# A change to a kernel

A Trainium2 kernel in Tile for eight cores. Each change is traced through the code before it is run; then its result is given, and at the end why.

## The inputs

From the reference program:

~~~python
D_MODEL = 2048
BATCH = 1
SEQ = 512
DEPTH = 1
N_MIXERS = 4
N_HEADS = 16
HEAD_DIM = D_MODEL // N_HEADS
MLA_HEADS = 16
MLA_Q_LORA = 512
MLA_KV_LORA = 512
MLA_NOPE = 128
MLA_ROPE = 64
MLA_V = 128
ROPE_THETA = 10000.0
HGRN_EXPAND = 128
HGRN_HEADS = D_MODEL // HGRN_EXPAND
HGRN_KDIM = HGRN_EXPAND
HGRN_VDIM = D_MODEL // HGRN_HEADS
HGRN_CHUNK = 64
Q_BLOCK = 128
MOBA_BLOCK = 256
MOBA_TOPK = 3
MOBA_Q_CHUNK = 16
D_FF = 4 * D_MODEL
ALPHA = float((2 * DEPTH) ** 0.25)
BETA = float((8 * DEPTH) ** -0.25)
LN_EPS = 1e-5
RMS_EPS = 1e-6
N_MLA_LAYERS = len(range(0, DEPTH, N_MIXERS))
N_HGRN_LAYERS = len(range(1, DEPTH, N_MIXERS))
N_SB_LAYERS = len(range(2, DEPTH, N_MIXERS))
N_MOBA_LAYERS = len(range(3, DEPTH, N_MIXERS))
kernel_name = "hybrid_mla_hgrn2_stickbreak_moba_deepnorm"
F32 = jnp.float32
_drawn_inputs = setup_float32
def setup_float32(seed: int = 0) -> dict:
    key = jax.random.key(0)
    ks = jax.random.split(key, 20)
    def dense(k, shape, fan_in, scale=1.0):
        return jax.random.normal(k, shape, F32) * (scale * fan_in ** -0.5)
    def gain(k, shape):
        return 1.0 + 0.05 * jax.random.normal(k, shape, F32)
    D = D_MODEL
    mla_in_w = MLA_Q_LORA + MLA_KV_LORA + MLA_ROPE
    return {
        "x": jax.random.normal(ks[0], (BATCH, SEQ, D), F32),
        "mla_w_in": dense(ks[1], (N_MLA_LAYERS, D, mla_in_w), D),
        "mla_q_norm": gain(ks[2], (N_MLA_LAYERS, MLA_Q_LORA)),
        "mla_kv_norm": gain(ks[3], (N_MLA_LAYERS, MLA_KV_LORA)),
        "mla_w_uq": dense(ks[4], (N_MLA_LAYERS, MLA_Q_LORA, MLA_HEADS * (MLA_NOPE + MLA_ROPE)), MLA_Q_LORA),
        "mla_w_ukv": dense(ks[5], (N_MLA_LAYERS, MLA_KV_LORA, MLA_HEADS * (MLA_NOPE + MLA_V)), MLA_KV_LORA),
        "mla_w_o": dense(ks[6], (N_MLA_LAYERS, MLA_HEADS * MLA_V, D), MLA_HEADS * MLA_V, BETA),
        "hgrn_w_in": dense(ks[7], (N_HGRN_LAYERS, D, 4 * D), D),
        "hgrn_lb_logits": 0.1 * jax.random.normal(ks[8], (DEPTH, D), F32),
        "hgrn_o_norm": gain(ks[9], (N_HGRN_LAYERS, D)),
        "hgrn_w_o": dense(ks[10], (N_HGRN_LAYERS, D, D), D, BETA),
        "sb_w_in": dense(ks[11], (N_SB_LAYERS, D, 3 * D), D),
        "sb_w_o": dense(ks[12], (N_SB_LAYERS, D, D), D, BETA),
        "moba_w_in": dense(ks[13], (N_MOBA_LAYERS, D, 3 * D), D),
        "moba_w_o": dense(ks[14], (N_MOBA_LAYERS, D, D), D, BETA),
        "ln_g": gain(ks[15], (DEPTH, 2, D)),
        "ln_b": 0.02 * jax.random.normal(ks[16], (DEPTH, 2, D), F32),
        "mlp_w1": dense(ks[17], (DEPTH, D, D_FF), D),
        "mlp_w2": dense(ks[18], (DEPTH, D_FF, D), D_FF, BETA),
    }
def setup_float32(seed=0):
    import zlib
    import numpy as np
    out = dict(_drawn_inputs(seed))
    spreads = {}
    factors = {'mla_q_norm': 8.0, 'mla_kv_norm': 8.0}
    for name, (base, spread) in spreads.items():
        noise = np.random.default_rng([zlib.crc32(name.encode()), seed]).standard_normal(out[name].shape)
        drawn = base * np.exp(spread * noise) if base else spread * noise
        out[name] = __import__('jax').numpy.asarray(drawn.astype(out[name].dtype))
    for name, factor in factors.items():
        out[name] = (out[name] * factor).astype(out[name].dtype)
    return out
def setup_inputs():
    return {k: jnp.asarray(v).astype(jnp.bfloat16) for k, v in setup_float32(0).items()}
~~~

## The kernel

This version passes the check below.

~~~python
from functools import partial
import ml_dtypes
import numpy as np
import concourse.bass as bass
from concourse import mybir
BF = mybir.dt.bfloat16
F32 = mybir.dt.float32
F16 = mybir.dt.float16
ACT = mybir.ActivationFunctionType
ALU = mybir.AluOpType
AX = mybir.AxisListType
ET = mybir.EngineType
G8 = [list(range(8))]
ALPHA = float(2 ** 0.25)
LN_EPS = 1e-5
RMS_EPS = 1e-6
SCALE = float(192 ** -0.5)
CORES = ("core_a", "core_b", "hbm")
def input_shard_spec():
    return {
        "x": (None, "core_a", None),
        "mla_w_uq": (None, None, CORES),
        "mla_w_ukv": (None, None, CORES),
        "mla_w_o": (None, None, CORES),
        "mlp_w1": (None, None, CORES),
        "mlp_w2": (None, CORES, None),
    }
def rope_tables():
    inv = 1.0 / (10000.0 ** (np.arange(0, 64, 2, dtype=np.float32) / np.float32(64)))
    ang = np.arange(512, dtype=np.float32)[:, None] * inv[None, :].astype(np.float32)
    c, s = np.cos(ang).T, np.sin(ang).T
    return c, s
def kernel(tc, ins, outs):
    nc = tc.nc
    out = outs[0]
    x = ins["x"]
    nc.scalar.preload_act_table_set("natural_log_exp_and_others")
    with (
        tc.sbuf_pool(name="w", bufs=1) as wp,
        tc.sbuf_pool(name="t", bufs=2) as tp,
        tc.psum_pool(name="ps", bufs=8) as pp,
    ):
        def bank(dt=F32, n=512):
            return pp.tile([128, n], dt, name="bank", tag="bank")
        def sb(shape, dt, name, tag=None):
            return wp.tile(shape, dt, name=name, **({"tag": tag} if tag else {}))
        pid = nc.sync.partition_id()
        pid_dve = nc.vector.partition_id()
        quarter = pid % 4
        pr = np.arange(128)
        bf = ml_dtypes.bfloat16
        blk_np = ((pr[:, None] // 8 == pr[None, :] // 8) / 2048.0).astype(np.float32)
        sel8_np = (pr[None, :] % 8 == np.arange(8)[:, None]).astype(bf)
        rc, rs = rope_tables()
        tab_np = np.stack([rc, rs], 1).astype(np.float16)
        sign = np.where(pr // 32 % 2 == 0, 1.0, -1.0)
        rep_np = np.stack([np.eye(32)[:, pr % 32], np.eye(32)[:, pr % 32] * sign], 1).astype(np.float16)
        ktab_np = np.stack([a.reshape(2, 16, 2, 2, 128).transpose(4, 2, 0, 3, 1) for a in (rc, rs)], 1).reshape(128, 2, 2, 64).astype(np.float16)
        ones = sb([128, 128], BF, "ones")
        junk = sb([128, 512], BF, "junk")
        nc.vector.memset(junk[:], 0.0)
        nc.vector.memset(ones[:], 1.0)
        ident = sb([128, 128], BF, "ident")
        nc.gpsimd.affine_select(out=ident[:], in_=ones[:], compare_op=ALU.is_equal, fill=0.0, base=0, pattern=[[-1, 128]], channel_multiplier=1)
        permq = sb([128, 128], BF, "permq")
        iv, pv = (a[:].rearrange("p (a s j) -> p a s j", a=2, s=2) for a in (ident, permq))
        mask = sb([128, 128], BF, "mask")
        nc.gpsimd.affine_select(out=mask[:], in_=junk[:, 0:128], compare_op=ALU.is_ge, fill=-1e30, base=0, pattern=[[-1, 128]], channel_multiplier=1)
        xs = [sb([128, 2048], BF, f"x{t}", f"yb{t}") for t in range(2)]
        win = sb([128, 16, 256], BF, "win", "hid")
        wrope = sb([128, 16, 16], BF, "wrope")
        w_in = ins["mla_w_in"][0].rearrange("(k p) c -> p k c", p=128)
        tabd = nc.inline_tensor(tab_np)
        for t in range(2):
            nc.sync.dma_start(out=xs[t][:], in_=x[0, t * 128:(t + 1) * 128, :])
        for i in range(4):
            nc.sync.dma_start(out=win[:, 4 * i:4 * i + 4, :], in_=w_in[:, 4 * i:4 * i + 4, bass.ds(quarter * 256, 256)])
        vec = sb([40, 128], BF, "vec")
        vecO = sb([2, 128], BF, "vecO")
        rows = lambda a: a.rearrange("(k p) -> k p", p=128)
        nc.scalar.dma_start(out=vec[0:4, :], in_=rows(ins["mla_q_norm"][0]))
        nc.scalar.dma_start(out=vec[4:8, :], in_=rows(ins["mla_kv_norm"][0]))
        nc.scalar.dma_start(out=vec[8:24, :], in_=rows(ins["ln_g"][0, 0]))
        nc.scalar.dma_start(out=vec[24:40, :], in_=rows(ins["ln_b"][0, 0]))
        wuq = sb([128, 4, 384], BF, "wuq", "wuq")
        nc.sync.dma_start(out=wuq[:], in_=ins["mla_w_uq"][0].rearrange("(k p) c -> p k c", p=128))
        nc.sync.dma_start(out=wrope[:], in_=w_in[:, :, bass.ds(quarter * 16 + 1024, 16)])
        tab32 = sb([32, 2, 512], F16, "tab32", "obuf")
        nc.sync.dma_start(out=tab32[:], in_=tabd[:])
        ktab = sb([128, 2, 2, 64], F16, "ktab", "rowsT")
        ktabd = nc.inline_tensor(ktab_np)
        nc.sync.dma_start(out=ktab[:], in_=ktabd[:])
        wkv = sb([128, 4, 512], BF, "wkv", "wkv")
        nc.sync.dma_start(out=vecO[:], in_=rows(ins["ln_g"][0, 0])[bass.ds(pid * 2, 2), :])
        def const(shape, dt, name, arr, tag=None):
            t = sb(shape, dt, name, tag)
            d = nc.inline_tensor(arr, name=name + "_d")
            nc.gpsimd.dma_start(out=t[:], in_=d[:])
            return t
        sel8 = const([8, 128], BF, "sel8", sel8_np)
        gbs = sb([8, 4, 256], BF, "gbs")
        for i, n in enumerate(("ln_g", "ln_b")):
            nc.gpsimd.dma_start(out=gbs[:, i::2, :], in_=ins[n][0].rearrange("i (b f) -> b i f", b=8))
        rep = const([32, 2, 128], F16, "rep", rep_np)
        epsr = sb([128, 1], F32, "epsr")
        nc.vector.memset(epsr[:], RMS_EPS)
        epsl = sb([128, 1], F32, "epsl")
        nc.vector.memset(epsl[:], LN_EPS)
        big = sb([128, 4 * 2048], BF, "big")
        ag1 = [big[:, i * 2048:(i + 1) * 2048].bitcast(F16).rearrange("p (r f) -> p r f", r=8) for i in range(2)]
        krw = big[:, 4096:4352].bitcast(F16).rearrange("p (r f) -> p r f", r=8)
        xcT = sb([128, 2, 512], BF, "xcT")
        oT = [[sb([128, 8, 256], BF, f"oT{H}{h}") for h in range(2)] for H in range(2)]
        zTx = [sb([128, 8, 258], BF, f"zT0{c}") for c in range(2)]
        zT = [[a[:, :, 0:256] for a in zTx], [a[:] for a in oT[0]]]
        ob = [zT[t // 2][t % 2] for t in range(4)]
        rq = sb([128, 8, 2], F32, "rq")
        rx = [sb([128, 8, 4], F32, f"rx{H}") for H in range(2)]
        nN = oT[1][0][:, 0:4, :]
        shared = [big[:], xcT[:], rq[:]] + [b[:] for q in oT for b in q] + [a for a in zT[0]] + [b[:] for b in rx]
        wo = sb([128, 16, 256], BF, "wo")
        w1 = sb([128, 16, 1024], BF, "w1")
        w2 = sb([128, 8, 2048], BF, "w2")
        wor = ins["mla_w_o"][0].rearrange("(k p) c -> p k c", p=128)
        w1r = ins["mlp_w1"][0].rearrange("(k p) c -> p k c", p=128)
        w2r = ins["mlp_w2"][0].rearrange("(k p) c -> p k c", p=128)
        with (
            tc.collective(replica_groups=G8, shared_outs=shared, sems=32) as cc,
            tc.manual_schedule(engines={ET.PE, ET.Activation, ET.DVE, ET.Pool, ET.SP}),
        ):
            S = iter(cc.sems)
            def send(dst, src, how, **kw):
                s = next(S)
                inc = cc.remote_dma_broadcast_einops(dst, src, remote_sem=s, **how, **kw)
                return lambda: cc.wait_inc(s, inc, acquire=[dst])
            AG = {"repeat": "R p f -> S p R f"}
            arrive = {}
            def gate(dst, src):
                nc.vector.tensor_copy(dst, src)
            for i in range(2):
                nc.gpsimd.tensor_copy(pv[:, :, i], iv[:, :, 1 - i])
            krz = sb([128, 2, 512], F16, "krz")
            nc.gpsimd.memset(krz[:], 0.0)
            def warm(n):
                b = bank()
                for i in range(n):
                    nc.tensor.matmul(b[:], ones[:, 0:128], junk[:], start=True, stop=True)
            warm(7)
            gbx = sb([128, 4, 256], BF, "gbx")
            def gains2():
                for i in range(2):
                    b = bank()
                    nc.tensor.matmul(b[:], sel8[:], gbs[:, 2 * i:2 * i + 2, :].rearrange("p i f -> p (i f)"), start=True, stop=True)
                    nc.scalar.activation(gbx[:, 2 * i:2 * i + 2, :].rearrange("p i f -> p (i f)"), b[:], ACT.Copy, scale=ALPHA if i == 0 else 1.0)
            xT = sb([128, 16, 256], BF, "xT", "xT2")
            for t in range(2):
                for g in range(2):
                    b = bank(BF, 1024)
                    for i in range(8):
                        nc.tensor.transpose(b[:, i * 128:(i + 1) * 128], xs[t][:, (g * 8 + i) * 128:(g * 8 + i + 1) * 128], ident[:])
                    (nc.vector.tensor_copy if g == 0 else nc.scalar.copy)(
                        xT[:, g * 8:(g + 1) * 8, t * 128:(t + 1) * 128], b[:].rearrange("p (k c) -> p k c", k=8))
            bt = bank(BF, 1024)
            nc.tensor.transpose(bt[:, 0:40], vec[:], ident[0:40, 0:40])
            gv = sb([128, 42], F32, "gv")
            nc.vector.tensor_copy(gv[:, 0:40], bt[:, 0:40])
            for c in range(2):
                nc.vector.tensor_copy(zTx[c][:, :, 256:258].rearrange("p k i -> p i k"), gv[:, 8:40].rearrange("p (i k c) -> p c i k", i=2, c=2)[:, c])
            gains2()
            xo = sb([128, 16, 64], BF, "xo", "xo")
            nc.vector.tensor_copy(xo[:], xT[:, :, bass.ds((pid_dve % 4) * 64, 64)])
            p1 = sb([128, 2, 256], F16, "p1", "p1")
            gown = sb([128, 2], F32, "gown")
            nc.vector.tensor_copy(gown[:], gv[:, bass.ds((pid_dve % 4) * 2, 2)])
            sq = sb([128, 2, 256], BF, "sq", "sq")
            hps = [bank(), bank()]
            def mm1(c, ks):
                for k in ks:
                    nc.tensor.matmul(hps[c][:, 0:256], win[:, k, c * 128:(c + 1) * 128], xT[:, k, :], start=k == 0, stop=k == 15)
            def send_h(c):
                nc.scalar.activation(p1[:, c, :], hps[c][:, 0:256], ACT.Copy, scale=gown[:, c:c + 1])
                arrive["ag1", c] = send(ag1[c], p1[:, c, :], AG)
                nc.scalar.activation(sq[:, c, :], hps[c][:, 0:256], ACT.Square)
            mm1(0, range(0, 8))
            mm1(1, range(0, 4))
            mm1(0, range(8, 16))
            send_h(0)
            mm1(1, range(4, 16))
            send_h(1)
            b = bank()
            for t in range(2):
                for k in range(16):
                    nc.tensor.matmul(b[:, t * 16:(t + 1) * 16], xT[:, k, t * 128:(t + 1) * 128], wrope[:, k, :], start=k == 0, stop=k == 15)
            krp = sb([128, 32], F16, "krp")
            nc.vector.tensor_copy(krp[:], b[:, 0:32])
            arrive["kr"] = send(krw, krp[:], AG)
            for i in range(2):
                nc.gpsimd.tensor_copy(wkv[:, i, 0:1], junk[:, 0:1])
                nc.sync.dma_start(out=wkv[:, i::2, :], in_=ins["mla_w_ukv"][0].rearrange("(k p) c -> p k c", p=128)[:, i::2, :])
            tab = sb([128, 2, 512], F16, "tab", "tab")
            tb = []
            for i in range(2):
                tb.append(bank())
                nc.tensor.matmul(tb[i][:], rep[:, i, :], tab32[:, i, :], start=True, stop=True)
            b = bank()
            for t in range(2):
                for c in range(2):
                    nc.tensor.matmul(b[:, t:t + 1], sq[:, c, t * 128:(t + 1) * 128], ones[:, 0:1], start=c == 0, stop=c == 1)
            ssq = sb([128, 2], F32, "ssq")
            nc.vector.tensor_copy(ssq[:], b[:, 0:2])
            arrive["ssq"] = send(rq[:], ssq[:], AG)
            nc.scalar.copy(tab[:, 0, :], tb[0][:])
            nc.vector.tensor_copy(tab[:, 1, :], tb[1][:])
            def load_w1(ch, i):
                sl = (slice(None), slice(8 * i, 8 * i + 8), slice(ch * 512, ch * 512 + 512))
                nc.sync.dma_start(out=w1[sl], in_=w1r[sl])
            nc.gpsimd.tensor_copy(wo[:, 0, 0:1], junk[:, 0:1])
            for i in range(2):
                nc.sync.dma_start(out=wo[:, 8 * i:8 * i + 8, :], in_=wor[:, 8 * i:8 * i + 8, :])
            wq4 = wuq[:].rearrange("p k (h c) -> p k h c", h=2)
            wqr = sb([128, 4, 2, 64], BF, "wqr")
            nc.vector.tensor_copy(wqr[:], wq4[:, :, :, 128:192])
            bt = bank(BF, 1024)
            nc.tensor.transpose(bt[:, 0:2], vecO[:], ident[0:2, 0:2])
            nc.vector.tensor_copy(gv[:, 40:42], bt[:, 0:2])
            lora = lambda br, k, H: ag1[k % 2][:, H * 4 + br * 2 + k // 2, 0:256]
            qn = sb([128, 2, 512], F16, "qn")
            kn = sb([128, 2, 512], F16, "kn")
            qr = sb([128, 512], F16, "qr")
            vv = sb([128, 4, 256], F16, "vv")
            rst = sb([128, 2, 2, 2], F32, "rst")
            rsq = sb([128, 2, 2], F32, "rsq")
            cols = lambda H: slice(H * 256, H * 256 + 256)
            def token_scales():
                s8 = tp.tile([128, 4, 2], F32, name="s8")
                nc.vector.tensor_tensor(s8[:], rq[:, 0:8:2, :], rq[:, 1:8:2, :], ALU.add)
                nc.scalar.activation(s8[:], s8[:], ACT.Ln, bias=epsr[:], scale=1.0 / 512)
                nc.scalar.activation(rst[:].rearrange("p a b t -> p (a b) t"), s8[:], ACT.Exp, scale=-0.5)
                nc.vector.tensor_scalar(rsq[:], rst[:, :, 0, :], SCALE, None, ALU.mult)
            banks = {}
            def group(key, lhs, rhs, ks):
                if key not in banks:
                    banks[key] = bank()
                for k in ks:
                    nc.tensor.matmul(banks[key][:, 0:256], lhs(k), rhs(k), start=k == 0, stop=k == 3)
            every = (0, 2, 1, 3)
            def q_nope(H, ks=every):
                for h in range(2):
                    group(("qn", H, h), lambda k: wuq[:, k, h * 192:h * 192 + 128], lambda k: lora(0, k, H), ks)
            def q_nope2(H):
                for h in range(2):
                    nc.scalar.copy(qn[:, h, cols(H)], banks["qn", H, h][:, 0:256])
            def q_rope(H, ks=every):
                group(("qr", H), lambda k: wqr[:, k], lambda k: lora(0, k, H), ks)
            def q_rope2(H):
                b = banks["qr", H]
                t1 = tp.tile([128, 256], F32, name="tq0", bufs=1)
                t2 = tp.tile([128, 256], F16, name="tq1", bufs=1)
                nc.vector.tensor_tensor(t2[:], b[:, 0:256], tab[:, 1, cols(H)], ALU.mult)
                nc.vector.tensor_tensor(t1[:], b[:, 0:256], tab[:, 0, cols(H)], ALU.mult)
                banks["tq", H] = t1, t2
            def q_rope3(H):
                t1, t2 = banks["tq", H]
                b = bank()
                nc.tensor.matmul(b[:, 0:256], permq[:], t2[:], start=True, stop=True)
                nc.vector.tensor_tensor(qr[:, cols(H)], b[:, 0:256], t1[:], ALU.add)
            rks = {}
            dgk = {}
            def k_scale(H, eng):
                for t in range(2):
                    dgk[H, t] = tp.tile([128, 128], F16, name="dgk", bufs=4)
                    eng.tensor_scalar(dgk[H, t][:], ident[:], rst[:, H, 1, t:t + 1], None, ALU.mult)
            def k_scale2(H):
                b = bank()
                for t in range(2):
                    nc.tensor.matmul(b[:, t * 128:(t + 1) * 128], ones[:], dgk[H, t][:], start=True, stop=True)
                rks[H] = tp.tile([128, 256], F32, name="rk")
                nc.scalar.copy(rks[H][:], b[:, 0:256])
            def k_nope(H, ks=every):
                for h in range(2):
                    group(("kn", H, h), lambda k: wkv[:, k, h * 256:h * 256 + 128], lambda k: lora(1, k, H), ks)
            def k_nope2(H):
                for h in range(2):
                    nc.vector.tensor_tensor(kn[:, h, cols(H)], banks["kn", H, h][:, 0:256], rks[H][:], ALU.mult)
            rot = {}
            def k_rope(H, eng):
                raw = krw[:, H * 4:H * 4 + 4, :].rearrange("p q c -> p (q c)")
                if H == 0:
                    rot["t"] = sb([128, 2, 2, 64], F32, "kt", "sq")
                    rot["r"] = sb([128, 2, 2, 2, 64], F16, "rot", "p1")
                t = rot["t"]
                raw = raw.rearrange("p (s c) -> p s c", s=2)
                for i in range(2):
                    eng.tensor_tensor(t[:, i], raw, ktab[:, i, H:H + 1, :].to_broadcast([128, 2, 64]), ALU.mult)
                rot[H] = rot["r"][:, H]
                v = lambda a: a.rearrange("p (q t j) -> p t q j", q=2, t=2)
                for i, op in enumerate((ALU.subtract, ALU.add)):
                    for h in range(2):
                        o = rot[H][:, :, h, i * 32:i * 32 + 32].rearrange("p t (q j) -> p t q j", q=2)
                        eng.tensor_tensor(o, v(t[:, 0, i]), v(t[:, 1, 1 - i]), op)
            def k_rope2(H):
                b = bank()
                for t in range(2):
                    nc.tensor.matmul(b[:, t * 128:(t + 1) * 128], rot[H][:, t].rearrange("p h c -> p (h c)"), ident[:], start=True, stop=True)
                for h in range(2):
                    p = slice(h * 64, h * 64 + 64)
                    nc.scalar.copy(krz[p, h, cols(H)], b[p, 0:256])
            def values(H, ts=range(2)):
                for t in ts:
                    b = bank()
                    for k in range(4):
                        nc.tensor.matmul(b[:, 0:256], lora(1, k, H)[:, t * 128:(t + 1) * 128],
                                         wkv[:, k, :].rearrange("p (h s c) -> p s h c", h=2, s=2)[:, 1], start=k == 0, stop=k == 3)
                    nc.scalar.activation(vv[:, H * 2 + t, :], b[:, 0:256], ACT.Copy, scale=rst[:, H, 1, t:t + 1])
            obuf = sb([128, 2, 2, 256], BF, "obuf", "obuf")
            po = {}
            att = {}
            def att1(h, t):
                n = (t + 1) * 128
                H = t // 2
                b = bank()
                nc.tensor.matmul(b[:, 0:n], qn[:, h, t * 128:n], kn[:, h, 0:n], start=True, stop=False)
                nc.tensor.matmul(b[:, t * 128:n], ident[:], mask[:], start=False, stop=False)
                nc.tensor.matmul(b[:, 0:n], qr[:, t * 128:n], krz[:, h, 0:n], start=False, stop=True)
                nm = tp.tile([128, 1], F32, name="nm", bufs=3)
                nc.vector.reduce_max(nm[:], b[:, 0:n], AX.X, negate=True)
                nms = tp.tile([128, 1], F32, name="nms", bufs=3)
                r = rsq[:, H, t % 2:t % 2 + 1]
                nc.vector.tensor_tensor(nms[:], nm[:], r, ALU.mult)
                P = tp.tile([128, 512], F16, name="P", bufs=4)
                l = tp.tile([128, 1], F32, name="l", bufs=4)
                nc.scalar.activation(P[:, 0:n], b[:, 0:n], ACT.Exp, bias=nms[:], scale=r, accum_out=l[:])
                att[h, t] = P, l
            def att_d(h, t):
                P, l = att[h, t]
                rl = tp.tile([128, 1], F32, name="rl", bufs=4)
                nc.vector.reciprocal(rl[:], l[:])
                dg = tp.tile([128, 128], F16, name="dg", bufs=4)
                nc.vector.tensor_scalar(dg[:], ident[:], rl[:], None, ALU.mult)
                att[h, t] = P, dg
            def att2(h, ts, copy):
                b = bank()
                n = 0
                for t in ts:
                    P, dg = att[h, t]
                    for k in range(t + 1):
                        nc.tensor.matmul(b[:, n:n + 128], P[:, k * 128:(k + 1) * 128], dg[:], start=True, stop=True)
                        n += 128
                PT = tp.tile([128, 512], F16, name="PT", bufs=4)
                copy(PT[:, 0:n], b[:, 0:n])
                n = 0
                for t in ts:
                    att[h, t] = PT[:, n:n + (t + 1) * 128]
                    n += (t + 1) * 128
            def att3(h, t):
                PT = att[h, t]
                H = t // 2
                if t % 2 == 0:
                    po[H, h] = bank()
                o = po[H, h][:, (t % 2) * 128:(t % 2) * 128 + 128]
                for k in range(t + 1):
                    nc.tensor.matmul(o, vv[:, k, h * 128:(h + 1) * 128], PT[:, k * 128:(k + 1) * 128], start=k == 0, stop=k == t)
                if t % 2 == 1:
                    (nc.scalar.copy if h else nc.vector.tensor_copy)(obuf[:, H, h, :], po[H, h][:, 0:256])
                    arrive["o", H, h] = send(oT[H][h][:], obuf[:, H, h, :], AG)
            py = {}
            xg = sb([128, 2, 512], F32, "xg")
            def residual1():
                arrive["xc"]()
                for c in range(2):
                    nc.vector.tensor_scalar(xg[:, c, :], xcT[:, c, :], gv[:, 40 + c:41 + c], ALPHA, ALU.mult, ALU.mult)
            def proj(H, h):
                for c in range(2):
                    if h == 0:
                        py[H, c] = bank()
                    for R in range(8):
                        nc.tensor.matmul(py[H, c][:, 0:256], wo[:, 2 * R + h, c * 128:(c + 1) * 128], oT[H][h][:, R, :],
                                         start=h == 0 and R == 0, stop=h == 1 and R == 7)
            zz = sb([128, 4, 2, 512], BF, "zz", "zz")
            zg, z, zs, nn = zz[:, 0], zz[:, 1], zz[:, 2], zz[:, 3].rearrange("p c f -> p (c f)").rearrange("p (t f) -> p t f", t=4)
            st = sb([128, 2, 4], F32, "st")
            def resid(H):
                cols = slice(H * 256, H * 256 + 256)
                for c in range(2):
                    nc.vector.scalar_tensor_tensor(zg[:, c, cols], py[H, c][:, 0:256], gv[:, 40 + c:41 + c], xg[:, c, cols], ALU.mult, ALU.add)
                    arrive["z", H, c] = send(zT[H][c], zg[:, c, cols], AG)
            def resid2(H):
                cols = slice(H * 256, H * 256 + 256)
                for c in range(2):
                    nc.vector.scalar_tensor_tensor(z[:, c, cols], xcT[:, c, cols], ALPHA, py[H, c][:, 0:256], ALU.mult, ALU.add)
                    nc.scalar.activation(zs[:, c, cols], z[:, c, cols], ACT.Square)
            def stats(H):
                b = bank()
                for t in range(2):
                    m = slice(H * 256 + t * 128, H * 256 + t * 128 + 128)
                    for i, src in enumerate((z, zs)):
                        for c in range(2):
                            nc.tensor.matmul(b[:, t * 2 + i:t * 2 + i + 1], src[:, c, m], ones[:, 0:1], start=c == 0, stop=c == 1)
                nc.vector.tensor_copy(st[:, H, :], b[:, 0:4])
                arrive["st", H] = send(rx[H][:], st[:, H, :], AG)
            mr = sb([128, 2, 2, 4], F32, "mr")
            msB = sb([128, 2, 2, 256], F16, "msB", "tab")
            dgm = sb([128, 2, 2, 128], F16, "dgm", "rowsT")
            def stats2(H):
                arrive["st", H]()
                s4 = tp.tile([128, 2, 2], F32, name="s4")
                nc.vector.tensor_reduce(s4[:].rearrange("p a b -> p (a b)"), rx[H][:].rearrange("p r f -> p f r"), AX.X, ALU.add)
                mean = mr[:, H, :, 0]
                nc.vector.tensor_scalar(mean, s4[:, :, 0], 1.0 / 2048, None, ALU.mult)
                m2 = tp.tile([128, 2], F32, name="m2")
                nc.vector.tensor_tensor(m2[:], mean, mean, ALU.mult)
                var = tp.tile([128, 2], F32, name="var")
                nc.vector.scalar_tensor_tensor(var[:], s4[:, :, 1], 1.0 / 2048, m2[:], ALU.mult, ALU.subtract)
                lv = tp.tile([128, 2], F32, name="lv")
                nc.scalar.activation(lv[:], var[:], ACT.Ln, bias=epsl[:])
                nc.scalar.activation(mr[:, H, :, 1], lv[:], ACT.Exp, scale=-0.5)
                nc.scalar.activation(mr[:, H, :, 2], lv[:], ACT.Exp, scale=-1.0)
                nc.scalar.activation(mr[:, H, :, 3], lv[:], ACT.Exp, scale=0.5)
                for t in range(2):
                    for i in range(2):
                        nc.vector.tensor_scalar(dgm[:, i, t, :], ident[:], mr[:, H, t, 3 * i:3 * i + 1], 2.0 * i - 1.0, ALU.mult, ALU.mult)
            def stats3(H):
                b = bank()
                for i in range(2):
                    for t in range(2):
                        nc.tensor.matmul(b[:, i * 256 + t * 128:i * 256 + t * 128 + 128], ones[:], dgm[:, i, t, :], start=True, stop=True)
                nc.scalar.copy(msB[:, H].rearrange("p i c -> p (i c)"), b[:])
            cs = sb([128, 8, 2], F32, "cs")
            hid = sb([128, 8, 512], BF, "hid", "hid")
            pm = {}
            def up(H, g, c, Rs=range(8)):
                fs = range(4 * g, 4 * g + 4)
                n = 258 if H == 0 else 256
                src = zTx[c] if H == 0 else zT[1][c]
                if c == 0:
                    if Rs[0] == 0:
                        for f in fs:
                            pm[H, f] = bank()
                    for R in Rs:
                        for f in fs:
                            nc.tensor.matmul(pm[H, f][:, 0:n], w1[:, 2 * R, f * 128:(f + 1) * 128], src[:, R, :], start=R == 0, stop=False)
                    return
                for f in fs:
                    for R in range(8):
                        nc.tensor.matmul(pm[H, f][:, 0:n], w1[:, 2 * R + 1, f * 128:(f + 1) * 128], src[:, R, :], start=False, stop=R == 7)
                    b = pm[H, f]
                    if H == 0:
                        nc.vector.tensor_copy(cs[:, f, :], b[:, 256:258])
                    t1 = tp.tile([128, 256], F32, name="t1")
                    nc.vector.scalar_tensor_tensor(t1[:], msB[:, H, 0, :], cs[:, f, 0:1], b[:, 0:256], ALU.mult, ALU.add)
                    t2 = tp.tile([128, 256], BF, name="t2")
                    nc.vector.scalar_tensor_tensor(t2[:], msB[:, H, 1, :], cs[:, f, 1:2], t1[:], ALU.mult, ALU.add)
                    rl = tp.tile([128, 256], BF, name="relu", bufs=2)
                    nc.scalar.activation(rl[:], t2[:], ACT.Relu)
                    nc.vector.tensor_tensor(hid[:, f, H * 256:H * 256 + 256], rl[:], rl[:], ALU.mult)
            def normed(H):
                for t in range(2):
                    b = bank(BF, 1024)
                    for c in range(2):
                        nc.tensor.transpose(b[:, c * 128:(c + 1) * 128], z[:, c, H * 256 + t * 128:H * 256 + t * 128 + 128], ident[:])
                    nc.vector.tensor_scalar(nn[:, H * 2 + t, :], b[:, 0:256], mr[:, H, t, 0:1], mr[:, H, t, 1:2], ALU.subtract, ALU.mult)
            ah = sb([128, 4, 256], BF, "ah", "xo")
            def residual2():
                w = send(nN, nn, {"rearrange": "R (S j) t f -> S (j R) t f"})
                w()
                bc = lambda i: gbx[:, i:i + 1, :].to_broadcast([128, 4, 256])
                nc.vector.tensor_tensor(ah[:], nN, bc(0), ALU.mult)
                nc.vector.tensor_tensor(ah[:], ah[:], bc(1), ALU.add)
            ybs = {}
            rbh = [[big[:, t * 2048 + hf * 1024:t * 2048 + hf * 1024 + 1024].rearrange("p (r f) -> p r f", r=8) for hf in range(2)] for t in range(4)]
            rbq = [rbh[3][1].rearrange("p r f -> p (r f)")[:, i * 512:(i + 1) * 512].rearrange("p (r f) -> p r f", r=8) for i in range(2)]
            w2v = w2[:].rearrange("p k (b s f) -> p k s b f", b=8, s=2)
            w2q = w2[:].rearrange("p k (b s q f) -> p k s q b f", b=8, s=2, q=2)
            def down(t, after={}):
                yb = sb([128, 2, 1024], BF, f"yb{t}", ("yb0", "yb1", "xT2")[t % 3])
                s = mr[:, t // 2, t % 2, 2:3]
                how = {"rearrange": "R (S j) (b f) -> S (j b) R f"}
                for c in range(4):
                    hf, bh = c // 2, c % 2
                    fine = t == 3 and hf == 1
                    if fine and bh == 1:
                        for i, (lo, n) in enumerate(((0, 4), (4, 2), (6, 2))):
                            b = bank()
                            for f in range(8):
                                nc.tensor.matmul(b[:, 0:n * 64], hid[:, f, t * 128:(t + 1) * 128], w2q[:, f, 1, 1, lo:lo + n, :], start=f == 0, stop=f == 7)
                            o = yb[:, 1, 512 + lo * 64:512 + lo * 64 + n * 64]
                            if i == 1:
                                nc.vector.tensor_scalar(o, b[:, 0:n * 64], s, None, ALU.mult)
                            else:
                                nc.scalar.activation(o, b[:, 0:n * 64], ACT.Copy, scale=s)
                    else:
                        b = bank()
                        for f in range(8):
                            for g in after.get((c, f), ()):
                                g()
                            w = w2q[:, f, 1, 0] if fine else w2v[:, f, hf, bh * 4:bh * 4 + 4, :]
                            nc.tensor.matmul(b[:], hid[:, f, t * 128:(t + 1) * 128], w, start=f == 0, stop=f == 7)
                        o = yb[:, hf, bh * 512:(bh + 1) * 512]
                        if c % 2 == 0 and not fine:
                            nc.vector.tensor_scalar(o, b[:], s, None, ALU.mult)
                        else:
                            nc.scalar.activation(o, b[:], ACT.Copy, scale=s)
                    if fine:
                        arrive["y", t, 1 + bh] = send(rbq[bh], yb[:, 1, bh * 512:(bh + 1) * 512], how, sizes={"b": 8})
                    elif bh == 1:
                        arrive["y", t, hf] = send(rbh[t][hf], yb[:, hf, :], how, sizes={"b": 8})
            fin = {}
            sqj = sb([128, 128], BF, "sqj")
            def norm2a(t, i):
                arrive["y", t, i]()
                if i == 0:
                    fin[t] = tp.tile([128, 256], F32, name="z2"), tp.tile([128, 3, 2], F32, name="s6")
                z2, s6 = fin[t]
                if t == 3:
                    n = slice(0, 128) if i == 0 else slice(64 + i * 64, 128 + i * 64)
                    m = 128 if i == 0 else 64
                    b = bank()
                    src = rbh[3][0] if i == 0 else rbq[i - 1]
                    for R in range(8):
                        nc.tensor.matmul(b[:, 0:m], ident[:], src[:, R, :], start=R == 0, stop=False)
                    nc.tensor.matmul(b[:, 0:m], ident[:], ah[:, t, n], start=False, stop=True)
                    nc.vector.tensor_scalar(z2[:, n], b[:, 0:m], 0.0, None, ALU.add, ALU.add, accum_out=s6[:, i, 0:1])
                    nc.vector.scalar_tensor_tensor(sqj[:, 0:m], z2[:, n], 1.0, z2[:, n], ALU.mult, ALU.mult, accum_out=s6[:, i, 1:2])
                else:
                    n = slice(i * 128, i * 128 + 128)
                    nc.vector.tensor_reduce(z2[:, n], rbh[t][i].rearrange("p r f -> p f r"), AX.X, ALU.add)
                    nc.vector.scalar_tensor_tensor(z2[:, n], ah[:, t, n], 1.0, z2[:, n], ALU.mult, ALU.add, accum_out=s6[:, i, 0:1])
                    nc.scalar.activation(sqj[:], z2[:, n], ACT.Square, accum_out=s6[:, i, 1:2])
            def norm2b(t):
                z2, s6 = fin[t]
                ms = bank()
                m = 3 if t == 3 else 2
                for i in range(m):
                    nc.tensor.matmul(ms[:, 0:2], blk[:], s6[:, i, :], start=i == 0, stop=i == m - 1)
                nv = tp.tile([128, 1], F32, name="nv")
                nc.vector.tensor_scalar(nv[:], ms[:, 0:1], ms[:, 0:1], ms[:, 1:2], ALU.mult, ALU.subtract)
                lv = tp.tile([128, 1], F32, name="lv2")
                nc.scalar.activation(lv[:], nv[:], ACT.Ln, bias=epsl[:], scale=-1.0)
                nc.vector.scalar_tensor_tensor(z2[:], z2[:], ms[:, 0:1], gbx[:, 2, :], ALU.subtract, ALU.mult)
                rstd = tp.tile([128, 1], F32, name="rstd")
                nc.scalar.activation(rstd[:], lv[:], ACT.Exp, scale=-0.5)
                of = tp.tile([128, 256], BF, name="of")
                nc.vector.scalar_tensor_tensor(of[:], z2[:], rstd[:], gbx[:, 3, :], ALU.mult, ALU.add)
                if t < 3:
                    arrive["out", t] = send(ob[t], of[:], AG)
                else:
                    for i in range(4):
                        p = slice(i * 32, i * 32 + 32)
                        arrive["out", t, i] = send(ob[t][p], of[p], AG)
            def store(t):
                dst = out[0, t * 128:(t + 1) * 128, :].rearrange("(r j) (b f) -> (j b) r f", r=8, b=8)
                if t < 3:
                    arrive["out", t]()
                    nc.sync.dma_start(out=dst, in_=ob[t])
                else:
                    for i in range(4):
                        p = slice(i * 32, i * 32 + 32)
                        arrive["out", t, i]()
                        nc.sync.dma_start(out=dst[p], in_=ob[t][p])
            A = [(0, 0), (0, 1), (1, 0), (1, 1)]
            B = [(0, 2), (1, 2), (0, 3), (1, 3)]
            act, dve = nc.scalar.copy, nc.vector.tensor_copy
            even, odd = (0, 2), (1, 3)
            arrive["ag1", 0]()
            q_nope(0, even)
            q_rope(0, even)
            arrive["kr"]()
            k_rope(0, nc.gpsimd)
            arrive["ssq"]()
            token_scales()
            k_scale(0, nc.vector)
            arrive["ag1", 1]()
            q_rope(0, odd)
            q_nope(0, odd)
            k_scale2(0)
            k_nope(0, even)
            k_rope2(0)
            k_nope(0, odd)
            q_rope2(0)
            q_rope3(0)
            q_nope2(0)
            k_nope2(0)
            arrive["xc"] = send(xcT[:], xo[:], {"rearrange": "R p (S c) m -> S p c (R m)"})
            nc.gpsimd.tensor_copy(w1[:, 0, 0:1], junk[:, 0:1])
            load_w1(0, 0)
            k_rope(1, nc.gpsimd)
            k_scale(1, nc.gpsimd)
            blk = const([128, 128], F32, "blk", blk_np)
            values(0, (0,))
            att1(*A[0])
            att1(*A[1])
            att1(*A[2])
            att1(*A[3])
            values(0, (1,))
            for a in A:
                att_d(*a)
            k_scale2(1)
            k_rope2(1)
            q_nope(1)
            k_nope(1)
            att2(0, (0, 1), act)
            att2(1, (0, 1), dve)
            q_nope2(1)
            k_nope2(1)
            q_rope(1)
            for a in A:
                att3(*a)
            q_rope2(1)
            q_rope3(1)
            gate(w1[:, 8, 0:1], obuf[:, 0, 1, 0:1])
            load_w1(0, 1)
            residual1()
            for a in B:
                att1(*a)
            arrive["o", 0, 0]()
            proj(0, 0)
            arrive["o", 0, 1]()
            proj(0, 1)
            att_d(*B[0])
            att_d(*B[1])
            att_d(*B[2])
            resid(0)
            gate(w1[:, 0, 512:513], zg[:, 1, 255:256])
            load_w1(1, 0)
            att_d(*B[3])
            att2(0, (2,), act)
            att2(1, (2,), dve)
            values(1)
            att2(0, (3,), act)
            att2(1, (3,), dve)
            resid2(0)
            arrive["z", 0, 0]()
            up(0, 0, 0, range(0, 3))
            att3(*B[0])
            att3(*B[2])
            stats(0)
            att3(*B[1])
            att3(*B[3])
            gate(w1[:, 8, 512:513], obuf[:, 1, 1, 0:1])
            load_w1(1, 1)
            up(0, 0, 0, range(3, 8))
            stats2(0)
            arrive["z", 0, 1]()
            stats3(0)
            up(0, 0, 1)
            arrive["o", 1, 0]()
            arrive["o", 1, 1]()
            proj(1, 0)
            proj(1, 1)
            resid(1)
            resid2(1)
            up(0, 1, 0, range(0, 3))
            stats(1)
            gate(w2[:, 0, 0:1], st[:, 1, 0:1])
            for i in range(4):
                nc.sync.dma_start(out=w2[:, 2 * i:2 * i + 2, :], in_=w2r[:, 2 * i:2 * i + 2, :])
            up(0, 1, 0, range(3, 8))
            stats2(1)
            up(0, 1, 1)
            stats3(1)
            arrive["z", 1, 0]()
            up(1, 0, 0)
            normed(0)
            normed(1)
            residual2()
            arrive["z", 1, 1]()
            up(1, 0, 1)
            up(1, 1, 0)
            up(1, 1, 1)
            down(0)
            for t in range(3):
                down(t + 1, {(0, 4): (partial(norm2a, t, 0),), (1, 2): (partial(norm2a, t, 1),), (2, 4): (partial(norm2b, t), partial(store, t))})
            norm2a(3, 0)
            norm2a(3, 1)
            norm2a(3, 2)
            norm2b(3)
            store(3)
~~~

## The check

Each version is built for the chip and then run in the instruction-level simulator with its race detector on. The run must end, and the outputs must be finite and agree with the reference within bounds. A version can fail by a data race, a semaphore race, a deadlock, NaN or inf, wrong values, a read of memory that it has not written, or a refusal by the build. The simulator fills memory that was never written with NaN and refuses most reads of bytes that still belong to an earlier tile. Tile gives a tile its slot at its first write; tiles of one tag take their slots in the order in which the code first writes them, while other ready work may be reordered; a deadlock over slots is found when the kernel is built.

## Change 1, to the kernel above

~~~diff
--- before.py
+++ after.py
@@ -428,7 +428,7 @@
             cs = sb([128, 8, 2], F32, "cs")
             hid = sb([128, 8, 512], BF, "hid", "hid")
             pm = {}
-            def up(H, g, c, Rs=range(8)):
+            def up(H, g, c, Rs=range(8), hook=None):
                 fs = range(4 * g, 4 * g + 4)
                 n = 258 if H == 0 else 256
                 src = zTx[c] if H == 0 else zT[1][c]
@@ -443,16 +443,22 @@
                 for f in fs:
                     for R in range(8):
                         nc.tensor.matmul(pm[H, f][:, 0:n], w1[:, 2 * R + 1, f * 128:(f + 1) * 128], src[:, R, :], start=False, stop=R == 7)
-                    b = pm[H, f]
                     if H == 0:
-                        nc.vector.tensor_copy(cs[:, f, :], b[:, 256:258])
-                    t1 = tp.tile([128, 256], F32, name="t1")
-                    nc.vector.scalar_tensor_tensor(t1[:], msB[:, H, 0, :], cs[:, f, 0:1], b[:, 0:256], ALU.mult, ALU.add)
-                    t2 = tp.tile([128, 256], BF, name="t2")
-                    nc.vector.scalar_tensor_tensor(t2[:], msB[:, H, 1, :], cs[:, f, 1:2], t1[:], ALU.mult, ALU.add)
-                    rl = tp.tile([128, 256], BF, name="relu", bufs=2)
-                    nc.scalar.activation(rl[:], t2[:], ACT.Relu)
-                    nc.vector.tensor_tensor(hid[:, f, H * 256:H * 256 + 256], rl[:], rl[:], ALU.mult)
+                        nc.vector.tensor_copy(cs[:, f, :], pm[H, f][:, 256:258])
+                    if hook and f < fs[1]:
+                        continue
+                    if hook and f == fs[1]:
+                        hook()
+                        finish(H, f - 1)
+                    finish(H, f)
+            def finish(H, f):
+                t1 = tp.tile([128, 256], F32, name="t1")
+                nc.vector.scalar_tensor_tensor(t1[:], msB[:, H, 0, :], cs[:, f, 0:1], pm[H, f][:, 0:256], ALU.mult, ALU.add)
+                t2 = tp.tile([128, 256], BF, name="t2")
+                nc.vector.scalar_tensor_tensor(t2[:], msB[:, H, 1, :], cs[:, f, 1:2], t1[:], ALU.mult, ALU.add)
+                rl = tp.tile([128, 256], BF, name="relu", bufs=2)
+                nc.scalar.activation(rl[:], t2[:], ACT.Relu)
+                nc.vector.tensor_tensor(hid[:, f, H * 256:H * 256 + 256], rl[:], rl[:], ALU.mult)
             def normed(H):
                 for t in range(2):
                     b = bank(BF, 1024)
@@ -592,26 +598,27 @@
             att1(*A[2])
             att1(*A[3])
             values(0, (1,))
+            k_scale2(1)
+            k_rope2(1)
+            q_rope(1)
+            q_rope2(1)
             for a in A:
                 att_d(*a)
-            k_scale2(1)
-            k_rope2(1)
             q_nope(1)
+            q_rope3(1)
             k_nope(1)
             att2(0, (0, 1), act)
             att2(1, (0, 1), dve)
             q_nope2(1)
             k_nope2(1)
-            q_rope(1)
             for a in A:
                 att3(*a)
-            q_rope2(1)
-            q_rope3(1)
             gate(w1[:, 8, 0:1], obuf[:, 0, 1, 0:1])
             load_w1(0, 1)
             residual1()
             for a in B:
                 att1(*a)
+            values(1, (0,))
             arrive["o", 0, 0]()
             proj(0, 0)
             arrive["o", 0, 1]()
@@ -625,7 +632,7 @@
             att_d(*B[3])
             att2(0, (2,), act)
             att2(1, (2,), dve)
-            values(1)
+            values(1, (1,))
             att2(0, (3,), act)
             att2(1, (3,), dve)
             resid2(0)
@@ -641,23 +648,21 @@
             up(0, 0, 0, range(3, 8))
             stats2(0)
             arrive["z", 0, 1]()
-            stats3(0)
-            up(0, 0, 1)
+            up(0, 0, 1, hook=partial(stats3, 0))
             arrive["o", 1, 0]()
             arrive["o", 1, 1]()
             proj(1, 0)
             proj(1, 1)
             resid(1)
             resid2(1)
-            up(0, 1, 0, range(0, 3))
+            up(0, 1, 0, range(0, 5))
             stats(1)
             gate(w2[:, 0, 0:1], st[:, 1, 0:1])
             for i in range(4):
                 nc.sync.dma_start(out=w2[:, 2 * i:2 * i + 2, :], in_=w2r[:, 2 * i:2 * i + 2, :])
-            up(0, 1, 0, range(3, 8))
+            up(0, 1, 0, range(5, 8))
             stats2(1)
-            up(0, 1, 1)
-            stats3(1)
+            up(0, 1, 1, hook=partial(stats3, 1))
             arrive["z", 1, 0]()
             up(1, 0, 0)
             normed(0)
~~~

### Trace

1. The hunks in order.
 - `up` gains `hook=None`.
 - The tail of the `f` loop moves into `finish(H, f)`. With a hook, the first `f` is deferred, the hook runs at `fs[1]`, then two finishes run. This touches `pm`, `cs`, `msB`, `hid` and tags `t1`, `t2`, `relu`.
 - `k_scale2(1)`, `k_rope2(1)`, `q_rope(1)` and `q_rope2(1)` move ahead of `att_d`, and `q_rope3(1)` moves between `q_nope(1)` and `k_nope(1)`. This touches banks, `rk`, `krz`, `tq0`, `tq1` and `qr`.
 - `values(1)` splits: block 0 goes before `arrive["o", 0, 0]()`, block 1 stays. This touches a bank and `vv`.
 - `stats3(0)` and `stats3(1)` become hooks, and the split of `up(0, 1, 0, ...)` moves from 3 to 5. This touches `dgm`, `msB` and a bank.

2. `up(0, 0, 1, hook=...)` by hand, `fs` = 0..3. At f=0 eight matmuls end `pm[0,0]` with `stop=R == 7`, `cs[:, 0]` is copied, and `continue` is taken. At f=1 come eight matmuls and the `cs[:, 1]` copy, then `stats3(0)`, `finish(0,0)`, `finish(0,1)`. At f=2 and f=3 `f < fs[1]` and `f == fs[1]` are both false, so each gets one `finish`. Every f is finished once. For `up(0,1,1)`, `fs` = 4..7 and `fs[1]` = 5, so the pattern is the same. Without a hook (H=1) both tests fail and `finish` runs each trip; `cs` was filled during H=0. `finish` is bound before any call, and `partial` is imported.

3. Does a `finish` read `msB` before it is written? Within `up(0,0,1)`, `nc.scalar.copy(msB[:, H]...)` is issued in the hook, ahead of `finish(0,0)`. In `up(0,1,1)` the hook writes `msB[:, 1]` while `finish(0,4..7)` reads `msB[:, 0]`, which was written in the earlier hook. `up(1,0,1)` reads `msB[:, 1]` later still. The reads are covered.

4. `dgm` is one tile for both H. The order is `stats2(0)` write, hook matmuls of `stats3(0)`, then `stats2(1)` write, then `stats3(1)`. The hook of `up(0,0,1)` is traced well before `stats2(1)`, so the dependency runs the same way as before and Tile supplies the wait. H=0's factors cannot be replaced too early.

5. Slots for `msB` and `dgm`: `msB` shares tag `tab` with the rope table, whose last reader is `q_rope2(1)`. That reader now comes earlier and `msB`'s first write is in `stats3(0)`, so the old tile is finished with. `dgm` shares `rowsT` with `ktab`, last read by `k_rope(1, nc.gpsimd)`, traced long before `stats2(0)`.

6. PSUM slots, 8 of tag `bank`, numbered from `values(0,(0,))`.
 - 1 values, 2-5 `att1(A)`, 6 values, 7 `k_scale2(1)`, 8 `k_rope2(1)`, 9 `qr`, 10-11 `qn`, 12 `q_rope3`, 13-14 `kn`, 15-16 `att2`, 17-18 `po`.
 - Counted as if in rotation, the latest case, 9 follows 1 and 10-13 follow the four score banks. Score readers are `reduce_max` and Exp, issued earlier on DVE and ACT. 14 follows 6, and 15 follows 7, read by the ACT copy in `k_scale2`. 16 follows 8. 17 follows 9, read by `q_rope2(1)` on DVE. 18 waits at the latest for 10, read by `q_nope2(1)`, which precedes `att3`.
 - Could a PE instruction wait on a reader that itself waits on later PE work? Just before `q_nope2(1)` the unread banks are at most 10, 11, 13, 14, 15 and 16, six of eight. `q_rope3`'s add needs only its own matmul and the earlier `t1`. No cycle forms.

7. Continue: 19-22 `att1(B)`, 23 `values(1,(0,))`, 24-25 `py[0]`, 26-27 `att2`, 28 `values(1,(1,))`, 29-30 `att2`, 31-34 `pm[0,0..3]`, 35 `po[1,0]`, 36 stats, 37 `po[1,1]`, 38 `stats3(0)`. 32 and 33 wait at the latest for `py[0,*]`, whose last reader `resid2(0)` is ahead of `up`. 23 follows 15, long copied. 38 follows 30, copied by DVE. Then 39-40 `py[1]` wait at the latest for `pm[0,0..1]`, freed by `finish(0,0)` and `finish(0,1)`, both ahead of `proj(1,0)`. 41-44 `pm[0,4..7]` wait at the latest for 33-36, 45 stats for 37, 46 `stats3(1)` for 38. 47 onwards wait at the latest for `py[1]` and then `pm[0,4..5]`, freed inside `up(0,1,1)`. The hook bank fits even with four `pm` banks held.

8. Is a PSUM collision possible because `cs` for f=0 is read and `finish(0,0)` delayed while PE works on f=1 and the hook? `pm[0,0]`, `pm[0,1]` and the hook's tile are separate bank tiles. The Trainium skill's PSUM page makes a collision a matter of the same bank and quadrant, so different banks are clean. Each `first_mm` also clears only its own bank.

9. Rope tiles: `tq0` and `tq1` have `bufs=1`. Their H=0 users, the matmul and add of `q_rope3(0)`, are traced before `q_rope2(1)`, so the slots free without depending on later work. `q_rope3(1)` writes `qr[:, 256:512]`. `att1(A)` reads only columns below 256, and `att1(B)` comes after. `krz` behaves alike: `k_rope2(1)` writes `cols(1)` after the A scores.

10. Small pools: `l` and `P` have four buffers. `att_d(A)` and `att2(A)` still precede `att1(B)`, so the fifth tile of each has a release ahead of it. `rk` (two) holds H=0 and H=1. `dgk` holds four. `t1`, `t2` and `relu` are still used one f at a time.

11. Inputs of the moved reads: `q_rope(1)` and `values(1,(0,))` read `big` through `lora`, and both `arrive["ag1", ...]()` calls precede all of them. `rst` comes from `token_scales`. `dgk[1,t]` and `rot[1]` are Pool work traced before `values(0,(0,))`, with no wait on later work. `vv[:, 2]` is first used by `att3(B)`.

12. Remote overwrite: `big` is later the target of `y` sends. A peer sends `y` only after its `hid`, which needs every core's `z` for H=1, which follows each core's `att3(B)` and `o` sends. All `lora` reads come before that on PE, and the moves put `q_rope(1)` and `values(1, (0,))` earlier. `zT[1]` and `nN` keep their order against `proj`. No wait was removed; `stats(1)` still sends `st` before `stats2(1)` waits, so the split at 5 creates no cross-core cycle. `start=R == 0` and the bank allocation at `Rs[0] == 0` also hold with 0..4 and 5..7.

13. Weighing: the riskiest access is `finish(0,0)` reading `msB` and `pm[0,0]` after the deferred trip, closed by `hook()` standing before `finish(H, f - 1)` and by the separate bank. The arithmetic is the same, with reordered issue. No fault was found, so the forecast is a pass.

Verdict before the run: it passes the check (chance of passing: 92 in 100).

### Result

The version passed the check.

## Why change 1 passed

A near version read memory that it had not written, or went out of bounds:

~~~text
concourse.bass_interp.WorkerFailure: Worker process crashed during simulation: 2 (exit code 1), 4 (exit code 1), 5 (exit code 1), 6 (exit code 1), 7 (exit code 1), 8 (exit code 1)
Worker 2 raised RuntimeError: Attempt to read data for sbuf tensor msB_362 (id: 63) accessed memory that's potentially conflicting with
- tab_328 (line 46, id: 49)
(The other workers' errors are in this exception's `raised`, and on stderr.)
~~~

From that version to this one:

~~~diff
--- before.py
+++ after.py
@@ -444,16 +444,20 @@
                     for R in range(8):
                         nc.tensor.matmul(pm[H, f][:, 0:n], w1[:, 2 * R + 1, f * 128:(f + 1) * 128], src[:, R, :], start=False, stop=R == 7)
+                    if H == 0:
+                        nc.vector.tensor_copy(cs[:, f, :], pm[H, f][:, 256:258])
+                    if hook and f < fs[1]:
+                        continue
                     if hook and f == fs[1]:
                         hook()
-                    b = pm[H, f]
-                    if H == 0:
-                        nc.vector.tensor_copy(cs[:, f, :], b[:, 256:258])
-                    t1 = tp.tile([128, 256], F32, name="t1")
-                    nc.vector.scalar_tensor_tensor(t1[:], msB[:, H, 0, :], cs[:, f, 0:1], b[:, 0:256], ALU.mult, ALU.add)
-                    t2 = tp.tile([128, 256], BF, name="t2")
-                    nc.vector.scalar_tensor_tensor(t2[:], msB[:, H, 1, :], cs[:, f, 1:2], t1[:], ALU.mult, ALU.add)
-                    rl = tp.tile([128, 256], BF, name="relu", bufs=2)
-                    nc.scalar.activation(rl[:], t2[:], ACT.Relu)
-                    nc.vector.tensor_tensor(hid[:, f, H * 256:H * 256 + 256], rl[:], rl[:], ALU.mult)
+                        finish(H, f - 1)
+                    finish(H, f)
+            def finish(H, f):
+                t1 = tp.tile([128, 256], F32, name="t1")
+                nc.vector.scalar_tensor_tensor(t1[:], msB[:, H, 0, :], cs[:, f, 0:1], pm[H, f][:, 0:256], ALU.mult, ALU.add)
+                t2 = tp.tile([128, 256], BF, name="t2")
+                nc.vector.scalar_tensor_tensor(t2[:], msB[:, H, 1, :], cs[:, f, 1:2], t1[:], ALU.mult, ALU.add)
+                rl = tp.tile([128, 256], BF, name="relu", bufs=2)
+                nc.scalar.activation(rl[:], t2[:], ACT.Relu)
+                nc.vector.tensor_tensor(hid[:, f, H * 256:H * 256 + 256], rl[:], rl[:], ALU.mult)
             def normed(H):
                 for t in range(2):
~~~

The riskiest place is `up(0, 0, 1, hook=partial(stats3, 0))`, because `stats3(0)` makes the first write of `msB` and now runs inside the `f` loop that needs it.

In the near version the hook ran only at `f == fs[1]`, which is f=1, while the whole epilogue ran inline on every trip. So at f=0 `scalar_tensor_tensor(t1[:], msB[:, H, 0, :], ...)` came before any write. `msB` and the rope table `tab` share tag `tab`. The message names that pair: a read of `msB_362` hit memory still tied to `tab_328`. The message names no instruction, but the f=0 epilogue holds the only reads of `msB` that the near version issues before its first write, and the lines that differ defer those reads.

Here `if hook and f < fs[1]: continue` skips f=0's epilogue. At f=1 `hook()` comes first, then `finish(H, f - 1)` and `finish(H, f)`. The `cs` copy stays ahead of the `continue`, so `cs[:, 0]` is filled. In `up(0, 1, 1)` the finishes read `msB[:, 0]`, already written, so only the first call was exposed.

The kernel before change 1 called `stats3(0)` ahead of `up(0, 0, 1)`. The deciding rule comes from the code's order and the message: a tile must be written before it is read. The deferred `pm[0, 0]` is safe because `stats3` takes another bank.

The trace in hindsight. The forecast was right. Step 3 decided it: the `msB[:, 0]` write is issued in the hook ahead of `finish(0,0)`. Step 2 gave the trip order that this needs, and step 5 named the shared tag `tab` that the near run's message shows. Recounted, the bank order 1 to 46 holds, with 38 for `stats3(0)`, 39-40 for `py[1]` and 46 for `stats3(1)`. Step 12 says a peer's `y` needs z for H=1; `down(0)` reads only H=0 columns of `hid`, so that order rests on its place after `up(1, 1, 1)` on PE. The result leaves no simulator doubt over slots or the moved rope work; no chip run is shown.

To carry over. When a producer is moved into a loop as a hook at a later trip, check that every earlier trip's consumer is deferred past it, above all where the tile's tag still holds an older tile.
